# A change to a kernel

A Trainium2 kernel in Tile. Each change is traced through the code before it is run; then its result is given, and at the end why.

## The inputs

From the reference program:

~~~python
D_MODEL = 1024
BATCH = 1
SEQ = 256
DEPTH = 1
CHUNK = 64
D_SSM = D_MODEL // 2
SSM_GROUP = 16
N_GROUPS = D_SSM // SSM_GROUP
STATE = 64
N_HEADS = 8
HEAD_DIM = 64
D_ATTN = N_HEADS * HEAD_DIM
D_IN = D_SSM + 3 * D_ATTN
D_FF = 4 * D_MODEL
Q_BLOCK = 128
EPS = 1e-6
DT_MIN = 1e-3
DT_MAX = 1e-1
DEPTH_2 = 2
CONF_WIDTH = 512
CONF_KERNEL = 31
SC_WIDTH = 512
SC_KERNEL = 3
MLA_HEADS = 8
QK_NOPE = 64
QK_ROPE = 32
V_HEAD = 64
Q_LORA = 384
KV_LORA = 256
MLA_WIDTH = MLA_HEADS * V_HEAD
ROPE_THETA = 10000.0
N_BRANCH = 3
LN_EPS = 1e-5
RMS_EPS = 1e-6
DEEPNORM_ALPHA = (2 * DEPTH_2) ** 0.25
DEEPNORM_BETA = (8 * DEPTH_2) ** -0.25
ADA_SCALE = 0.5
IN_SIZES = (2 * CONF_WIDTH, CONF_WIDTH, 3 * SC_WIDTH, SC_WIDTH, Q_LORA, KV_LORA, QK_ROPE, MLA_WIDTH, N_BRANCH * D_MODEL)
D_IN_2 = 2 * CONF_WIDTH + CONF_WIDTH + 3 * SC_WIDTH + SC_WIDTH + Q_LORA + KV_LORA + QK_ROPE + MLA_WIDTH + N_BRANCH * D_MODEL
_drawn_inputs = setup_inputs
def setup_inputs(seed=0):
    out = dict(first_inputs(seed))
    for name, value in second_inputs(seed + 1).items():
        if name != "x":
            out[name + "_2"] = value
    return out
def setup_inputs(seed=0):
    import zlib
    import numpy as np
    out = dict(_drawn_inputs(seed))
    spreads = {}
    factors = {'norm_mix': 5.242,
     'A_re': 200.0,
     'A_im': 3.214,
     'log_dt': 3.423,
     'B_re': 4.565,
     'B_im': 4.572,
     'C_re': 4.59,
     'C_im': 4.588,
     'b_glu': 8.0,
     'b_gate': 8.0,
     'norm_mlp': 3.313,
     'norm_final': 2.754,
     'b_ada_2': 8.0,
     'conv_a_w_2': 3.494,
     'conv_a_b_2': 8.0,
     'ln_a_g_2': 8.0,
     'ln_a_b_2': 8.0,
     'w_a_out_2': 3.21,
     'q_norm_g_2': 8.0,
     'kv_norm_g_2': 8.0,
     'w_uq_2': 8.0,
     'w_ukv_2': 4.176,
     'w_c_out_2': 4.274}
    for name, (base, spread) in spreads.items():
        noise = np.random.default_rng([zlib.crc32(name.encode()), seed]).standard_normal(out[name].shape)
        drawn = base * np.exp(spread * noise) if base else spread * noise
        out[name] = __import__('jax').numpy.asarray(drawn.astype(out[name].dtype))
    for name, factor in factors.items():
        out[name] = (out[name] * factor).astype(out[name].dtype)
    return out
~~~

## The kernel

This version passes the check below. Parts that the changes do not touch are left out, as marked.

~~~python
import math
from contextlib import ExitStack
import numpy as np
import concourse.bass as bass
import concourse.tile as tile
from concourse import mybir
F32 = mybir.dt.float32
F32R = mybir.dt.float32r
I32 = mybir.dt.int32
AF = mybir.ActivationFunctionType
ALU = mybir.AluOpType
PSUM = bass.MemoryType.PSUM
ADD, SUB, MUL, MAX, MIN = ALU.add, ALU.subtract, ALU.mult, ALU.max, ALU.min
P = 128
T = 256
D = 1024
KT = 8
MAGIC = 1.5 * 2.0**23
# ... lines 19 to 22 left out
TWO_PI = 2.0 * math.pi
NLAYER = 2
def _cols(v):
    return np.ascontiguousarray(v.reshape(-1, P).T)
def _wblk(w, c0, c1, k0=0, k1=None):
    k1 = w.shape[0] if k1 is None else k1
    b = w[k0:k1, c0:c1].reshape((k1 - k0) // P, P, c1 - c0)
    return b.transpose(1, 0, 2).reshape(P, -1)
class Pack:
    def __init__(self):
        self.parts, self.at, self.n = [], {}, 0
    def add(self, name, a):
        a = np.asarray(a)
        a = a.reshape(P, -1)
        self.at[name] = (self.n, a.shape[1])
        self.n += a.shape[1]
        self.parts.append(a)
    def array(self):
        return np.ascontiguousarray(np.concatenate(self.parts, axis=1))
def layout(inp):
    g = {k: np.asarray(v) for k, v in inp.items()}
    arrays = {}
    x = g["x"][0]
    arrays["xT"] = np.ascontiguousarray(x.T.reshape(KT, P, T).transpose(1, 0, 2))
    def ssm(a):
        return a.reshape(16, 2 * 64).T
    p1 = Pack()
    p1.add("A_re", ssm(g["A_re"][0]))
    p1.add("A_im", ssm(g["A_im"][0]))
    p1.add("log_dt", ssm(np.broadcast_to(g["log_dt"][0][:, None], (32, 64))))
    p1.add("norm_mix", _cols(g["norm_mix"][0]))
    p1.add("iota", np.broadcast_to(np.arange(64, dtype=np.float32), (P, 64)))
    p1.add("c", _cols(g["c_2"][0]))
    p2, pb = Pack(), Pack()
    for n in ("B_re", "B_im"):
# ... lines 58 to 65 stand in the diff
    s = np.arange(T)[None, :]
    m05 = np.concatenate([(s[:, :P] < q), (s < q + P)], axis=1).astype(np.float32) * np.float32(0.5)
    pb.add("m05", m05)
    big = np.where(s - P <= q, 0.0, BIG).astype(np.float32)
    p2.add("big", big)
    d1 = np.zeros((P, 386), np.float32)
    d1[:, 128] = 1.0
    d1[:, 385] = 1.0
    pb.add("d1", d1)
    perm = np.zeros((P, P), np.float32)
    for m in range(P):
        i = m % 32
        if i < 16:
            perm[m + 16, m] = -1.0
        else:
            perm[m - 16, m] = 1.0
    p2.add("perm", perm)
    inv = (10000.0 ** (-np.arange(0, 32, 2, dtype=np.float64) / 32)).astype(np.float32)
    p2.add("inv", np.tile(inv, 8).reshape(P, 1))
    pb.add("b_gate", _cols(g["b_gate"][0]))
    pb.add("b_glu", _cols(g["b_glu"][0]))
    p2.add("norm_mlp", _cols(g["norm_mlp"][0]))
    p2.add("norm_final", _cols(g["norm_final"]))
    p3 = Pack()
    for l in range(NLAYER):
        p3.add(f"b_ada{l}", _cols(g["b_ada_2"][l]))
        p3.add(f"caw{l}", g["conv_a_w_2"][l].reshape(31, 4, P).transpose(2, 1, 0))
        p3.add(f"cab{l}", _cols(g["conv_a_b_2"][l]))
        p3.add(f"lag{l}", _cols(g["ln_a_g_2"][l]))
        p3.add(f"lab{l}", _cols(g["ln_a_b_2"][l]))
        p3.add(f"cbw{l}", g["conv_b_w_2"][l].reshape(3, 4, P).transpose(2, 1, 0))
        p3.add(f"qng{l}", _cols(g["q_norm_g_2"][l]))
        p3.add(f"kvg{l}", _cols(g["kv_norm_g_2"][l]))
        p3.add(f"lng{l}", _cols(g["ln_g_2"][l]))
        p3.add(f"lnb{l}", _cols(g["ln_b_2"][l]))
    packs = {"p1": p1, "pb": pb, "p2": p2, "p3": p3}
    for k, p in packs.items():
        arrays[k] = p.array()
    arrays["pos"] = np.ascontiguousarray(g["positions_2"])
    chunks = []
    def put(kind, kt, cols, a):
        assert a.shape == (P, kt * cols), (kind, a.shape, kt, cols)
        chunks.append((kind, kt, cols, a))
# ... lines 109 to 124 left out
    for l in range(NLAYER):
        wa = g["w_ada_2"][l]
        ada.append([("ada%d" % l, 1, 1024, _wblk(wa, 1024 * r, 1024 * r + 1024, P * k, P * k + P))
                    for r in range(3) for k in range(KT)])
    for i in range(32):
        put("ff1", 8, 128, _wblk(g["w_ff1"][0], 128 * i, 128 * i + 128))
        if i < 24:
            chunks.append(ada[0][i])
# ... lines 133 to 136 left out
    for l in range(NLAYER):
# ... lines 138 to 140 left out
        lat = np.concatenate([w[:, 3584:4224]] + [w[:, 4224:4256]] * 4, axis=1)
        colblk("lat", lat, 0, 768)
        colblk("cg", w, 4256, 4768)
        wq = g["w_uq_2"][l].reshape(384, 8, 96)
        wq = np.concatenate([wq[:, :, :64].reshape(384, 512), wq[:, :, 64:].reshape(384, 256)], axis=1)
        colblk("uq", wq, 0, 768, 256)
        wkv = g["w_ukv_2"][l].reshape(256, 8, 128)
        wkv = np.concatenate([wkv[:, :, :64].reshape(256, 512), wkv[:, :, 64:].reshape(256, 512)], axis=1)
        colblk("ukv", wkv, 0, 1024, 512)
        colblk("xb", w, 1536, 2048)
        colblk("gc", w, 2560, 3072)
        colblk("gb", w, 2048, 2560)
        colblk("bg", w, 3072, 3584)
        colblk("ag", w, 1024, 1536)
        for i in range(24):
            put("ml", 8, 128, _wblk(w, 4768 + 128 * i, 4896 + 128 * i))
            if l + 1 < NLAYER:
                chunks.append(ada[l + 1][i])
        for i in range(4):
            for n in ("w_a_out_2", "w_b_out_2", "w_c_out_2"):
                put("out", 4, 256, _wblk(g[n][l], 256 * i, 256 * i + 256))
        colblk("wo", g["w_o_2"][l], 0, 1024)
    meta, off, flat = [], 0, []
    for kind, kt, cols, a in chunks:
        meta.append((kind, kt, cols, off))
        flat.append(np.ascontiguousarray(a).reshape(-1))
        off += kt * cols * P
# ... lines 168 to 174 stand in the diff
        self.l_pool = es.enter_context(tc.tile_pool(name="wl", bufs=nsplit))
        self.nraw, self.nsplit = nraw, nsplit
        self.raw, self.hl = {}, {}
        self.n_dma = self.n_split = self.n_used = 0
    def load_to(self, n):
        while self.n_dma < min(n, len(self.meta)):
            i = self.n_dma
            kind, kt, cols, off = self.meta[i]
            F = kt * cols
            t = self.raw_pool.tile([P, F], F32, name=f"raw{i}", tag="raw")
            src = self.w[off:off + P * F].rearrange("(p f) -> p f", p=P)
            self.nc.sync.dma_start(t, src)
            self.raw[i] = t
            self.n_dma += 1
    def split_to(self, n):
        while self.n_split < min(n, len(self.meta)):
            i = self.n_split
            kind, kt, cols, _ = self.meta[i]
            self.n_split += 1
            if kind.startswith("ada"):
                continue
            self.load_to(i + 1)
            F = kt * cols
# ... lines 198 to 201 left out
            for a in range(0, F, step):
                s = slice(a, min(F, a + step))
                self.nc.scalar.copy(h[:, s], raw[:, s])
                self.nc.vector.tensor_tensor(l[:, s], raw[:, s], h[:, s].bitcast(F32), SUB)
            self.hl[i] = (h, l)
    def take(self, kind):
        i = self.n_used
        k, kt, cols, _ = self.meta[i]
# ... lines 210 to 215 left out
    def take_raw(self, kind):
        i = self.n_used
        assert self.meta[i][0] == kind, (i, self.meta[i], kind)
# ... lines 219 to 221 left out
    def ahead(self):
        cnt, j = 0, self.n_used
        while j < len(self.meta) and cnt < self.nsplit - 1:
            cnt += not self.meta[j][0].startswith("ada")
            j += 1
        lo = min([self.n_split] + list(self.raw))
        j = min(j, lo + self.nraw)
        self.split_to(j)
        lo = min([self.n_split] + list(self.raw))
        self.load_to(lo + self.nraw)
def program(nc, tc, aps, at, meta, out, dbg=None):
    with ExitStack() as es:
        _program(nc, tc, es, aps, at, meta, out, dbg or {})
def _program(nc, tc, es, aps, at, meta, out, dbg):
    V, A, G, PE = nc.vector, nc.scalar, nc.gpsimd, nc.tensor
    mm, act = PE.matmul, A.activation
    tt, ts, stt = V.tensor_tensor, V.tensor_scalar, V.scalar_tensor_tensor
    scan = V.tensor_tensor_scan
    const = es.enter_context(tc.tile_pool(name="const", bufs=1))
    hlp = es.enter_context(tc.tile_pool(name="hl", bufs=1))
    res = es.enter_context(tc.tile_pool(name="res", bufs=1))
    small = es.enter_context(tc.tile_pool(name="small", bufs=2))
    one = es.enter_context(tc.tile_pool(name="one", bufs=1))
    pmm = es.enter_context(tc.tile_pool(name="pmm", bufs=3, space=PSUM))
    psc = es.enter_context(tc.tile_pool(name="psc", bufs=2, space=PSUM))
    ptr = es.enter_context(tc.tile_pool(name="ptr", bufs=1, space=PSUM))
    pst = es.enter_context(tc.tile_pool(name="pst", bufs=1, space=PSUM))
    pada = es.enter_context(tc.tile_pool(name="pada", bufs=1, space=PSUM))
    uid = [0]
    def nm(s):
        uid[0] += 1
        return f"{s}_{uid[0]}"
    def debug(name, ap):
        if name in dbg:
            nc.sync.dma_start(dbg[name], ap)
    packs = {}
    def load_pack(pool, k):
        packs[k] = pool.tile([P, aps[k].shape[1]], F32, name="pk" + k)
        A.dma_start(packs[k], aps[k])
    def par(name):
        for k, t in packs.items():
            if name in at[k]:
                o, n = at[k][name]
                return t[:, o:o + n]
        raise KeyError(name)
    load_pack(const, "p1")
    xT = res.tile([P, KT, T], F32, name="xT", tag="resid")
    for q in range(2):
        nc.sync.dma_start(xT[:, 4 * q:4 * q + 4, :], aps["xT"][:, 4 * q:4 * q + 4, :])
    W = Weights(nc, tc, es, aps["w"], meta)
    W.load_to(2)
    b1s = ExitStack()
    b1 = b1s.enter_context(tc.tile_pool(name="b1", bufs=1))
    b1w = b1s.enter_context(tc.tile_pool(name="b1w", bufs=2))
    load_pack(b1, "pb")
    W.load_to(4)
    load_pack(const, "p2")
    ones = const.tile([P, P], F32, name="ones")
    ones32 = const.tile([P, 1], F32, name="ones32")
    halfpi = const.tile([P, 1], F32, name="halfpi")
    G.memset(ones, 1.0)
    G.memset(ones32, 1.0 / 32)
    G.memset(halfpi, math.pi / 2)
    ident = par("ident")
    tasks, deferred = [], []
    def defer(f, n=1):
        deferred.append([n, f])
    def tick():
# ... lines 290 to 295 left out
        for t in list(tasks):
            if next(t, StopIteration) is StopIteration:
                tasks.remove(t)
    def drain(gen=None):
        while (gen in tasks) if gen is not None else (tasks or deferred):
            tick()
    def mm3(ps, h, l, xh, xl, first, last):
        mm(ps, h, xh, start=first, stop=False)
        mm(ps, h, xl, start=False, stop=False)
        mm(ps, l, xh, start=False, stop=last)
    def hl_tiles(n, tag, pool=hlp):
        return (pool.tile([P, n, T], F32R, name=nm("H"), tag="H" + tag),
                pool.tile([P, n, T], F32R, name=nm("L"), tag="L" + tag))
    def mmtile():
        return pmm.tile([P, 2, T], F32, name=nm("mm"), tag="mm")
    def trtile():
        return ptr.tile([P, 512], F32, name=nm("tr"), tag="tr")
    def sctile():
        return psc.tile([P, 512], F32, name=nm("sc"), tag="sc")
# ... lines 315 to 318 left out
    def proj(kind, xh, xl, evac):
        ps = mmtile()
        ntile = 0
        while ntile < 2:
            h, l = W.take(kind)
            n = h.shape[1]
            for c in range(h.shape[2] // P):
                s = slice(c * P, c * P + P)
# ... lines 327 to 333 left out
    def rsqrt_n(a, n):
# ... lines 335 to 339 left out
        for _ in range(3):
            tt(t, cur, cur, MUL)
            stt(t, t, -0.5, a, MUL, MUL)
            stt(y, t, 1.5, cur, ADD, MUL)
# ... lines 344 to 347 left out
    def stat_mm(ps, src, k, n):
        nj = min(4, n)
        j = k % nj
        mm(ps[32 * j:32 * j + 32, :src.free_size()], ones[:, :32], src, start=k < nj, stop=k + nj >= n)
    def stat_rows(ps, parts):
        w = max(o for _, o in parts) + T
        sb = one.tile([P, 512], F32, name=nm("stsb"), tag="stsb")
        r = max(r for r, _ in parts)
        if len({r for r, _ in parts}) == 1:
            A.copy(sb[:r, :w], ps[:r, :w])
        else:
            for r, o in parts:
                A.copy(sb[:r, o:o + T], ps[:r, o:o + T])
        nar = trtile()
        i = 0
        for r, o in parts:
            for q in range(2):
                mm(nar[:, i:i + 1], sb[:r, o + q * P:o + q * P + P], ones32[:r, :], start=True, stop=True)
                i += 1
        return nar
    def bcast(cols):
        bs = []
        for i, c in enumerate(cols):
            b = one.tile([P, P], F32, name=nm("bc"), tag=f"bc{i}")
            ts(b, ones, c, None, MUL)
            bs.append(b)
        ps = trtile()
        for i, b in enumerate(bs):
            mm(ps[:, i * P:i * P + P], b, ident, start=True, stop=True)
        return ps
    def split_scaled(h, l, src, sc):
        act(h, src, AF.Copy, scale=sc)
        stt(l, src, sc, h.bitcast(F32), MUL, SUB)
    s5s = ExitStack()
    s5p = s5s.enter_context(tc.tile_pool(name="s5p", bufs=1))
    s5q = s5s.enter_context(tc.tile_pool(name="s5q", bufs=1))
    n16 = [P, 16]
    def t16(name):
        return s5p.tile(n16, F32, name=name)
    def exp_n(x, name):
        xc, k, r, p, o = (t16(name + c) for c in "xkrpo")
        ki = s5p.tile(n16, I32, name=name + "i")
        ts(xc, x, -87.0, 88.0, MAX, MIN)
        ts(k, xc, 1.0 / math.log(2.0), MAGIC, MUL, ADD)
        ts(k, k, MAGIC, None, SUB)
        stt(r, k, -0.693359375, xc, MUL, ADD)
        stt(r, k, 2.12194440e-4, r, MUL, ADD)
# ... lines 395 to 401 left out
    s5 = {}
    def s5_numbers():
        dt = exp_n(par("log_dt"), "ed")
        are, aim = par("A_re"), par("A_im")
        wr, wi, ph, r4x = (t16(n) for n in ("wr", "wi", "ph", "r4x"))
        tt(wr, are, dt, MUL)
        tt(wi, aim, dt, MUL)
        ts(ph, wi, 4.0 / TWO_PI, None, MUL)
        ts(r4x, wr, 4.0, None, MUL)
        s5["ph"] = ph
        s5["r4"] = exp_n(r4x, "e4")
        yield
        xr, xi = t16("xr"), t16("xi")
        ts(xr, wr, 1.0 / 256, -1.0, MUL, MAX)
        ts(xi, wi, 1.0 / 256, None, MUL)
        er, ei, t1, t2, t3 = (t16(n) for n in ("er", "ei", "e1", "e2", "e3"))
        pr, pi = t16("pr"), t16("pi")
        ts(pr, xr, 1.0 / 9, 1.0, MUL, ADD)
        ts(pi, xi, 1.0 / 9, None, MUL)
        for n in (8, 7, 6, 5, 4, 3, 2):
            stt(t1, xi, 1.0 / n, pi, MUL, MUL)
            stt(t2, xr, 1.0 / n, pr, MUL, MUL)
            stt(t3, xi, 1.0 / n, pr, MUL, MUL)
            stt(pi, xr, 1.0 / n, pi, MUL, MUL)
            stt(pr, t2, 1.0, t1, ADD, SUB)
            tt(pi, pi, t3, ADD)
        yield
        tt(t1, xr, pr, MUL)
        tt(t2, xi, pi, MUL)
        tt(er, t1, t2, SUB)
        tt(t1, xr, pi, MUL)
        tt(t2, xi, pr, MUL)
        tt(ei, t1, t2, ADD)
        for _ in range(8):
            ts(t3, er, 2.0, 2.0, MUL, ADD)
            tt(t2, ei, ei, MUL)
            stt(t1, er, 2.0, er, ADD, MUL)
            tt(er, t1, t2, SUB)
            tt(ei, t3, ei, MUL)
        yield
        d, cr, ci = t16("cd"), t16("cr"), t16("ci")
        tt(d, are, are, MUL)
        tt(t1, aim, aim, MUL)
        tt(d, d, t1, ADD)
        V.reciprocal(d, d)
        tt(t1, er, are, MUL)
        tt(t2, ei, aim, MUL)
        tt(cr, t1, t2, ADD)
        tt(t1, ei, are, MUL)
        tt(t2, er, aim, MUL)
        tt(ci, t1, t2, SUB)
# ... lines 453 to 562 stand in the diff
    n_gen = s5_numbers()
    next(n_gen)
    sqst = sttile()
    for k in range(KT):
        split_scaled(xh[:, k, :], xl[:, k, :], xT[:, k, :], gm[:, k:k + 1])
        if k % 2:
            next(n_gen, None)
    W.split_to(2)
    for _ in n_gen:
# ... lines 572 to 578 stand in the diff
            for q in (2 * p, 2 * p + 1):
                sq = small.tile([P, 2, T], F32, name=nm("sq"), tag="sq")
                act(sq, xT[:, 2 * q:2 * q + 2, :], AF.Square)
                sqs.append((q, sq))
            yield
            for q, sq in sqs:
                for c in range(2):
                    stat_mm(sqst, sq[:, c, :], 2 * q + c, KT)
        yield
        nar = stat_rows(sqst, [(P, 0)])
        a = col(2)
        ts(a, nar[:, 0:2], 1.0 / D, EPS, MUL, ADD)
        V.tensor_copy(rn, rsqrt_n(a, 2))
# ... lines 592 to 614 stand in the diff
    kT = [b1.tile([P, T], F32, name=f"kT{i}", tag=f"kT{i}") for i in range(4)]
    qT = [b1.tile([P, T], F32, name=f"qT{i}", tag=f"qT{i}") for i in range(4)]
    vt = b1.tile([P, 2, 512], F32, name="vt")
    def evac_r(dst):
        cnt = [0]
        def f(ps):
            i = cnt[0]
            cnt[0] += 1
            for c in range(2):
                tt(dst[2 * i + c], ps[:, c, :], Rm, MUL)
# ... lines 625 to 631 stand in the diff
    vps = [mmtile().rearrange("p a b -> p (a b)") for _ in range(2)]
    for part in range(4):
        h, l = W.take("v")
        for t in range(2):
            s = slice(t * P, t * P + P)
            for k in range(2):
                kk = 2 * part + k
                mm(vps[t], xh[:, kk, s], h[:, k, :], start=kk == 0, stop=False)
                mm(vps[t], xl[:, kk, s], h[:, k, :], start=False, stop=False)
                mm(vps[t], xh[:, kk, s], l[:, k, :], start=False, stop=kk == KT - 1)
        W.ahead()
        if part < 3:
            tick()
    for t in range(2):
        act(vt[:, t, :], vps[t], AF.Copy, scale=rn[:, t:t + 1])
    tick()
# ... lines 648 to 654 stand in the diff
        G.memset(f[:, 385:386], 0.0)
    yah, yal = [], []
    def attn1():
        st = {}
        def scores(h):
            ps = sctile()
            s, i = slice(64 * (h % 2), 64 * (h % 2) + 64), h // 2
            mm(ps[:, 0:128], qT[i][s, 0:128], kT[i][s, 0:128], start=True, stop=True)
            mm(ps[:, 128:384], qT[i][s, 128:256], kT[i][s, :], start=True, stop=True)
            be = b1w.tile([P, 384], F32, name=nm("be"), tag="abe")
            act(be, ps[:, 0:384], AF.Tanh, scale=1.0 / 16)
            F = Fb[h % 2]
            stt(be, be, 1.0, par("m05"), ADD, MUL)
            ts(F[:, 0:128], be[:, 0:128], -1.0, 1.0, MUL, ADD)
            ts(F[:, 129:385], be[:, 128:384], -1.0, 1.0, MUL, ADD)
            pp = b1w.tile([P, 386], F32, name=nm("pp"), tag="app")
            scan(pp[:, ::-1], F[:, ::-1], par("d1")[:, ::-1], 0.0, MUL, ADD)
            tt(be[:, 0:128], be[:, 0:128], pp[:, 1:129], MUL)
            tt(be[:, 128:384], be[:, 128:384], pp[:, 130:386], MUL)
            st[h] = be
        def trans(h):
            w = st[h]
            wT = b1w.tile([P, 384], F32, name=nm("wT"), tag="awT", bufs=3)
            ps = sctile()
            for b in range(3):
                PE.transpose(ps[:, b * P:b * P + P], w[:, b * P:b * P + P], ident)
            A.copy(wT, ps[:, 0:384])
            st[h] = wT
        def av(h):
            wT = st.pop(h)
            if h % 2 == 0:
                st["o"] = trtile()
            ps = st["o"]
            o = slice(64 * (h % 2), 64 * (h % 2) + 64)
            d = slice(64 * h, 64 * h + 64)
            mm(ps[o, 0:128], vt[:, 0, d], wT[:, 0:128], start=True, stop=True)
            mm(ps[o, 128:256], vt[:, 0, d], wT[:, 128:256], start=True, stop=False)
            mm(ps[o, 128:256], vt[:, 1, d], wT[:, 256:384], start=False, stop=True)
            if h % 2:
                i = h // 2
                yah.append(b1.tile([P, T], F32R, name=f"yah{i}", tag=f"kT{i}"))
                yal.append(b1.tile([P, T], F32R, name=f"yal{i}", tag=f"qT{i}"))
                A.copy(yah[i], ps[:, :T])
                tt(yal[i], ps[:, :T], yah[i].bitcast(F32), SUB)
        for i in range(10):
            if i < 8:
                scores(i)
            if 1 <= i < 9:
                trans(i - 1)
            if i >= 3 and i % 2:
# ... lines 705 to 770 stand in the diff
    hbl = b1.tile([P, 4], F32, name="hbl")
    ts(hbg, par("b_gate"), 0.5, None, MUL)
    ts(hbl, par("b_glu"), 0.5, None, MUL)
    cnt_g = [0]
    def evac_gate(ps):
        i = cnt_g[0]
        cnt_g[0] += 1
        t = b1w.tile([P, 2, T], F32, name=nm("gt"), tag="gt")
# ... lines 779 to 787 stand in the diff
    for i in range(8):
        proj("gate", xh, xl, evac_gate)
    drain(at1)
    drain(s5g)
    debug("ya", yah[1].bitcast(F32))
    s5s.close()
    b1m = b1s.enter_context(tc.tile_pool(name="b1m", bufs=2))
    ysh, ysl = hl_tiles(4, "ys", b1m)
    cnt_l = [0]
    def evac_glu(ps):
        i = cnt_l[0]
        cnt_l[0] += 1
        t = b1w.tile([P, 2, T], F32, name=nm("gt"), tag="gt")
        for c in range(2):
            o = 2 * i + c
            act(t[:, c, :], ps[:, c, :], AF.Tanh, bias=hbl[:, o:o + 1], scale=0.5)
        s = slice(2 * i, 2 * i + 2)
        stt(t, t, 1.0, g2[:, s, :], ADD, MUL)
        split_scaled(ysh[:, s, :], ysl[:, s, :], t, 0.25)
    for _ in range(2):
        proj("glu", gh, gl, evac_glu)
    debug("ys", ysh.bitcast(F32))
    mh, ml = hl_tiles(KT, "8")
    for i in range(4):
        s = slice(2 * i, 2 * i + 2)
        t = b1w.tile([P, 2, T], F32, name=nm("gt"), tag="gt")
        t2 = b1m.tile([P, 2, T], F32, name=nm("gt2"), tag="gt2")
        def ev_a(ps, t=t, i=i):
            stt(t, gth[:, 8 + 2 * i:10 + 2 * i, :], 1.0, ps, ADD, MUL)
        def ev_s(ps, t=t, t2=t2, s=s):
            stt(t2, gth[:, s, :], 1.0, ps, ADD, MUL)
            tt(t, t, t2, ADD)
# ... lines 820 to 823 left out
    packs.pop("pb")
# ... lines 825 to 827 left out
    h1 = mp.tile([P, KT, T], F32, name="h1")
    nh, nl = hl_tiles(KT, "n", mp)
    hidh, hidl = hl_tiles(32, "hid", mp)
    RS = mp.tile([P, T], F32, name="RS")
    gml = par("norm_mlp")
    sqs = sttile()
    cnt_o = [0]
    def square_later(sqst, src, i):
        sq = small.tile([P, 2, T], F32, name=nm("sq"), tag="sq")
        act(sq, src, AF.Square)
        def later():
            for c in range(2):
                stat_mm(sqst, sq[:, c, :], 2 * i + c, KT)
        defer(later)
    def evac_out(ps):
        i = cnt_o[0]
        cnt_o[0] += 1
        s = slice(2 * i, 2 * i + 2)
# ... lines 846 to 849 left out
    for _ in range(4):
        proj("wout", mh, ml, evac_out)
    debug("h1", h1)
    load_pack(const, "p3")
    def mlp_stats():
        yield
        yield
        nar = stat_rows(sqs, [(P, 0)])
        a, b = col(2), col(2, "b")
        ts(a, nar[:, 0:2], 1.0 / D, EPS, MUL, ADD)
        V.reciprocal(b, a)
        yield
        ps = bcast([b[:, 0:1], b[:, 1:2]])
        A.copy(RS, ps[:, :T])
    ada = [const.tile([P, 24], F32, name=f"ada{l}") for l in range(NLAYER)]
    crep = const.tile([P, KT, 32], F32, name="crep")
    ca = small.tile([P, KT], F32, name="cact", tag="cact")
    act(ca, par("c"), AF.Tanh, scale=0.5)
    stt(ca, ca, 1.0, par("c"), ADD, MUL)
    ts(ca, ca, 0.5, None, MUL)
    V.tensor_copy(crep, ca.unsqueeze(2).broadcast_to([P, KT, 32]))
    ada_st = {"n": 0}
    def ada_step(l):
        i = ada_st["n"]
        ada_st["n"] = (i + 1) % 24
        r, k = divmod(i, KT)
        raw = W.take_raw(f"ada{l}")
        if k == 0:
            ada_st["ps"] = pada.tile([P, T], F32, name=nm("ada"), tag="ada")
        ps = ada_st["ps"]
        for j in range(4):
            mm(ps[32 * j:32 * j + 32, :], crep[:, k, :], raw[:, T * j:T * j + T], start=k == 0, stop=k == KT - 1)
        if k == KT - 1:
            sb = one.tile([P, T], F32, name=nm("adasb"), tag="adasb")
            A.copy(sb, ps)
            def later():
                tp = trtile()
                for b in range(2):
                    PE.transpose(tp[:, b * P:b * P + P], sb[:, b * P:b * P + P], ident)
                v = lambda ap: ap[:, 8 * r:8 * r + 8].rearrange("p (j b) -> p b j", b=2)
                tt(v(ada[l]), tp[:, :T].rearrange("p (b j s) -> p b j s", b=2, s=32)[:, :, :, 0],
                   v(par(f"b_ada{l}")), ADD)
# ... lines 892 to 896 left out
    V.tensor_copy(identr, ident)
    V.tensor_copy(bigr, par("big"))
    def rope_tables(pool):
        pi = pool.tile([P, T], I32, name="posi", tag="r")
        A.dma_start(pi, aps["pos"].broadcast_to([P, T]))
        an, k, ab = (pool.tile([P, T], F32, name=n, tag=g) for n, g in (("ang", "q"), ("angk", "q"), ("anga", "r")))
        V.tensor_copy(an, pi)
        ts(an, an, par("inv"), None, MUL)
        ts(k, an, 1.0 / TWO_PI, MAGIC, MUL, ADD)
        ts(k, k, MAGIC, None, SUB)
        c1 = 6.28125
        c2 = float(np.float32(round((TWO_PI - c1) * 2**22) / 2.0**22))
        c3 = TWO_PI - c1 - c2
        for c in (c1, c2, c3):
            stt(an, k, -c, an, MUL, ADD)
        ts(an, an, 3.1415925, -3.1415925, MIN, MAX)
        stt(ab, an, -1.0, an, MUL, MAX)
        act(sinr, an, AF.Sin)
        act(cosr, ab, AF.Sin, bias=halfpi, scale=-1.0)
    rope_tables(mw)
    tasks.append(mlp_stats())
    cnt_f = [0]
    def evac_ff1(ps):
        i = cnt_f[0]
        cnt_f[0] += 1
        s = slice(2 * i, 2 * i + 2)
# ... lines 923 to 925 left out
        act(q, r, AF.Square)
        V.tensor_copy(hidh[:, s, :], q)
        tt(hidl[:, s, :], q, hidh[:, s, :].bitcast(F32), SUB)
    nada = 0
    for i in range(16):
        ps = mmtile()
        for c in range(2):
            h, l = W.take("ff1")
            for k in range(KT):
                mm3(ps[:, c, :], h[:, k, :], l[:, k, :], nh[:, k, :], nl[:, k, :], k == 0, k == KT - 1)
# ... lines 936 to 942 left out
    h2 = res.tile([P, KT, T], F32, name="h2", tag="resid")
    sqf = sttile()
    for i in range(4):
        ps = mmtile()
        for c in range(2):
            for kc in range(4):
                h, l = W.take("ff2")
                for k in range(KT):
                    kk = 8 * kc + k
                    mm3(ps[:, c, :], h[:, k, :], l[:, k, :], hidh[:, kk, :], hidl[:, kk, :], kk == 0, kk == 31)
# ... lines 953 to 955 left out
        s = slice(2 * i, 2 * i + 2)
        t = mw.tile([P, 2, T], F32, name=nm("r"), tag="r")
        tt(t, ps, RS.unsqueeze(1).broadcast_to([P, 2, T]), MUL)
# ... lines 959 to 961 left out
    drain()
    debug("h2", h2)
    uh, ul = hl_tiles(KT, "8")
    s1, ga = col(KT, "s1"), col(KT, "ga")
    stt(s1, ada[0][:, 8:16], 1.0, par("norm_final"), ADD, MUL)
    ts(ga, par("norm_final"), ALPHA, None, MUL)
    nar = stat_rows(sqf, [(P, 0)])
    a = col(2)
    ts(a, nar[:, 0:2], 1.0 / D, EPS, MUL, ADD)
    y = rsqrt_n(a, 2)
    ps = bcast([y[:, 0:1], y[:, 1:2]])
    RF = small.tile([P, T], F32, name="RF", tag="RF")
    A.copy(RF, ps[:, :T])
    for k in range(KT):
        t = mw.tile([P, T], F32, name=nm("t"), tag="q")
        sh = ada[0][:, k:k + 1]
        stt(t, h2[:, k, :], s1[:, k:k + 1], RF, MUL, MUL)
        act(uh[:, k, :], t, AF.Identity, bias=sh)
        stt(ul[:, k, :], t, sh, uh[:, k, :].bitcast(F32), ADD, SUB)
    xa = h2
    for k in range(KT):
        stt(xa[:, k, :], h2[:, k, :], ga[:, k:k + 1], RF, MUL, MUL)
    ms.close()
    debug("xa", xa)
    for l in range(NLAYER):
# ... lines 987 to 994 left out
        def counted(f):
            cnt = [0]
            def g(ps):
                i = cnt[0]
                cnt[0] += 1
                f(ps, i, slice(2 * i, 2 * i + 2))
# ... lines 1001 to 1004 left out
        G.memset(apad[:, :, 0:30], 0.0)
        cw = lp.tile([P, 4, 31], F32, name=nm("cw"))
        ts(cw, par(f"caw{l}").rearrange("p (c k) -> p c k", k=31), 0.5, None, MUL)
        def half_tanh(dst):
            return counted(lambda ps, i, s: act(dst[:, s, :], ps, AF.Tanh, scale=0.5))
        ev = half_tanh(tha)
        for _ in range(2):
            proj("a2", uh, ul, ev)
        ev = counted(lambda ps, i, s: stt(apad[:, s, 30:286], tha[:, s, :], 1.0, ps, ADD, MUL))
        for _ in range(2):
# ... lines 1015 to 1017 left out
        def conv_a():
            n = 0
            for ct in range(4):
                o = CC[:, ct, 0, :]
                ts(o, apad[:, ct, 30:286], cw[:, ct, 30:31], par(f"cab{l}")[:, ct:ct + 1], MUL, ADD)
                for k in range(30):
                    stt(o, apad[:, ct, k:k + T], cw[:, ct, k:k + 1], o, MUL, ADD)
                    n += 1
                    if n % 4 == 0:
                        yield
                act(CC[:, ct, 1, :], o, AF.Square)
            yield
# ... lines 1030 to 1032 left out
            yield
            nar = stat_rows(st, [(P, 0), (P, T)])
            r4 = ln_cols(nar, 512)
            yield
            while not ready:
                yield
            ps = bcast(r4)
            RM = lp.tile([P, 512], F32, name=nm("RM"), tag="RM")
            A.copy(RM, ps)
            for hf in range(2):
                s = slice(2 * hf, 2 * hf + 2)
                b2 = lambda o: RM[:, o:o + T].unsqueeze(1).broadcast_to([P, 2, T])
                z, w = CC[:, s, 0, :], CC[:, s, 1, :]
                tt(z, z, b2(0), MUL)
                tt(z, z, b2(T), SUB)
                for ct in (2 * hf, 2 * hf + 1):
                    ts(CC[:, ct, 0, :], CC[:, ct, 0, :], par(f"lag{l}")[:, ct:ct + 1],
                       par(f"lab{l}")[:, ct:ct + 1], MUL, ADD)
                act(w, z, AF.Tanh, scale=0.5)
                yield
                stt(w, w, 1.0, z, ADD, MUL)
                tt(w, w, ags[:, s, :], MUL)
                split_scaled(yah2[:, s, :], yal2[:, s, :], w, 0.25)
        def ln_cols(nar, n):
# ... lines 1057 to 1059 left out
            stt(b, a[:, 2:4], LN_EPS, b, ADD, SUB)
# ... lines 1061 to 1064 left out
        kvhl = t4("kv", F32R)
# ... lines 1066 to 1068 left out
        def f_lat(ps, i, s):
            for c in range(2):
                t = 2 * i + c
                src = ps[:, c, :]
                if t == 5:
                    A.copy(kpe, src)
# ... lines 1075 to 1088 left out
        for _ in range(3):
# ... lines 1090 to 1113 left out
        for _ in range(2):
# ... lines 1115 to 1125 left out
        for _ in range(3):
# ... lines 1127 to 1156 left out
        def attn2():
            t1 = wtile("acc")
# ... lines 1159 to 1167 left out
            def scores(h):
# ... lines 1169 to 1186 left out
                ri = col(2, "ri")
# ... lines 1188 to 1231 left out
        for _ in range(2):
# ... lines 1233 to 1242 left out
        for _ in range(2):
            proj("gc", uh, ul, ev)
        ev = counted(lambda ps, i, s: tt(yb[:, s, :], ps, yb[:, s, :], MUL))
        for _ in range(2):
# ... lines 1247 to 1255 left out
        for _ in range(2):
            proj("bg", uh, ul, ev)
        ev = twice_silu(ags)
        for _ in range(2):
# ... lines 1260 to 1275 left out
        drain()
# ... lines 1277 to 1307 left out
        for _ in range(4):
            proj("wo", mh, ml_, ev)
        drain()
        nar = stat_rows(str_, [(P, 0), (P, T)])
        ps = bcast(ln_cols(nar, D))
# ... lines 1313 to 1348 left out
def kernel(**inputs):
    import concourse.bacc as bacc
    from concourse.bass_utils import run_bass_kernel_spmd
    arrays, at, meta = layout(inputs)
# ... lines 1353 to 1363 left out
~~~

## The check

Each version is built for the chip and then run in the instruction-level simulator with its race detector on. The run must end, and the outputs must be finite and agree with the reference within bounds. A version can fail by a data race, a semaphore race, a deadlock, NaN or inf, wrong values, a read of memory that it has not written, or a refusal by the build. The simulator fills memory that was never written with NaN and refuses most reads of bytes that still belong to an earlier tile. Tile gives a tile its slot at its first write; tiles of one tag take their slots in the order in which the code first writes them, while other ready work may be reordered; a deadlock over slots is found when the kernel is built.

## Change 1, to the kernel above

~~~diff
--- before.py
+++ after.py
@@ -58,8 +58,7 @@
         pb.add(n, g[n][0].reshape(16, P, 16).transpose(1, 0, 2))
     for n in ("C_re", "C_im"):
         pb.add(n, g[n][0].transpose(0, 2, 1).reshape(16, P, 16).transpose(1, 0, 2))
-    dsk = g["D_skip"][0].reshape(16, 32).T
-    pb.add("D", np.broadcast_to(dsk[None], (4, 32, 16)).reshape(P, 16))
+    pb.add("D", _cols(g["D_skip"][0]))
     p2.add("ident", np.eye(P, dtype=np.float32))
     pb.add("ident32", np.tile(np.eye(32, dtype=np.float32), (4, 1)))
     q = np.arange(P)[:, None]
@@ -168,7 +167,7 @@
     arrays["w"] = np.concatenate(flat)
     return arrays, {k: p.at for k, p in packs.items()}, meta
 class Weights:
-    def __init__(self, nc, tc, es, w, meta, nraw=6, nsplit=4):
+    def __init__(self, nc, tc, es, w, meta, nraw=5, nsplit=3):
         self.nc, self.w, self.meta = nc, w, meta
         self.raw_pool = es.enter_context(tc.tile_pool(name="wraw", bufs=nraw))
         self.h_pool = es.enter_context(tc.tile_pool(name="wh", bufs=nsplit))
@@ -453,110 +452,91 @@
         tt(cr, cr, d, MUL)
         tt(ci, ci, d, MUL)
         s5["coef"] = (cr, ci)
-        ar = t16("a1r")
-        ts(ar, er, 1.0, None, ADD)
-        pw = {1: (ar, ei)}
+        pr, pi = PW
+        V.memset(pr[:, :, 0], 1.0)
+        V.memset(pi[:, :, 0], 0.0)
+        ts(pr[:, :, 1], er, 1.0, None, ADD)
+        V.tensor_copy(pi[:, :, 1], ei)
         for n, (u, v) in ((2, (1, 1)), (3, (2, 1)), (4, (2, 2))):
-            qr, qi = t16(f"a{n}r"), t16(f"a{n}i")
-            tt(t1, pw[u][0], pw[v][0], MUL)
-            tt(t2, pw[u][1], pw[v][1], MUL)
-            tt(qr, t1, t2, SUB)
-            tt(t1, pw[u][0], pw[v][1], MUL)
-            tt(t2, pw[u][1], pw[v][0], MUL)
-            tt(qi, t1, t2, ADD)
-            pw[n] = (qr, qi)
-        s5["pw"] = pw
-    Zs = [[s5p.tile([P, 4, 4, 32], F32, name=f"Z{c}{i}") for c in "ri"] for i in range(2)]
-    Hs = [s5p.tile([P, 4, 5, 32], F32, name=f"Hc{c}") for c in "ri"]
-    MT = s5p.tile([P, 4, P], F32, name="MT")
-    DI = s5p.tile([P, 4, 32], F32, name="DI")
-    for z in Zs[0] + Zs[1] + Hs + [MT]:
+            tt(t1, pr[:, :, u], pr[:, :, v], MUL)
+            tt(t2, pi[:, :, u], pi[:, :, v], MUL)
+            tt(pr[:, :, n], t1, t2, SUB)
+            tt(t1, pr[:, :, u], pi[:, :, v], MUL)
+            tt(t2, pi[:, :, u], pr[:, :, v], MUL)
+            tt(pi[:, :, n], t1, t2, ADD)
+        ts(nPi, pi, -1.0, None, MUL)
+    PW = [s5p.tile([P, 16, 5], F32, name=f"PW{c}") for c in "ri"]
+    nPi = s5p.tile([P, 16, 5], F32, name="nPWi")
+    Zs = [s5p.tile([P, 2, 4, 4, 32], F32, name=f"Z{i}") for i in range(2)]
+    Hs = [s5p.tile([P, 2, 4, 5, 32], F32, name=f"Hc{i}") for i in range(2)]
+    KTs = [s5p.tile([P, 4, P], F32, name=f"KT{i}") for i in range(2)]
+    for z in Zs + Hs + KTs:
         G.memset(z, 0.0)
-    def masked(t, j):
-        return [(slice(0, 64), t[0:64, :, j, 0:16]), (slice(64, 128), t[64:128, :, j, 16:32])]
     def v16(name, q):
         return par(name).rearrange("p (t c) -> p t c", c=16)[:, 4 * q:4 * q + 4, :]
-    gt = G.tensor_tensor
-    def s5_phase(q):
+    rot = {}
+    def s5_phase():
+        sh = [P, 16, 64]
+        nsin, cosT = (s5p.tile(sh, F32, name=n) for n in ("nsin", "cosT"))
+        tt(nsin, s5["ph"].unsqueeze(2).broadcast_to(sh), par("iota").unsqueeze(1).broadcast_to(sh), MUL)
+        ts(cosT, nsin, MAGIC, MAGIC, ADD, SUB)
+        tt(nsin, nsin, cosT, SUB)
+        stt(cosT, nsin, -1.0, nsin, MUL, MAX)
+        w = 6.2831845
+        act(nsin, nsin, AF.Sin, scale=-w)
+        act(cosT, cosT, AF.Sin, bias=halfpi, scale=-w)
+        rot.update(cos=cosT, nsin=nsin)
+    TE = G
+    def s5_tables(q):
+        gt = TE.tensor_tensor
         sl = slice(4 * q, 4 * q + 4)
-        sh = [P, 4, 64]
-        fr, kk = s5q.tile(sh, F32, name=nm("fr"), tag="fr"), s5q.tile(sh, F32, name=nm("kk"), tag="kk")
-        cosT, nsin, D0 = (s5q.tile(sh, F32, name=nm(n), tag=n) for n in ("cosT", "nsin", "D0"))
-        tt(fr, s5["ph"][:, sl].unsqueeze(2).broadcast_to(sh), par("iota").unsqueeze(1).broadcast_to(sh), MUL)
-        ts(kk, fr, MAGIC, MAGIC, ADD, SUB)
-        tt(fr, fr, kk, SUB)
-        stt(kk, fr, -1.0, fr, MUL, MAX)
-        w = 6.2831845
-        act(nsin, fr, AF.Sin, scale=-w)
-        act(cosT, kk, AF.Sin, bias=halfpi, scale=-w)
-        V.tensor_copy(D0, s5["r4"][:, sl].unsqueeze(2).broadcast_to(sh))
-        V.memset(D0[:, :, 0:1], 0.0)
-        return cosT, nsin, D0
-    def cmul(q, ar, ai, br, bi, outr, outi):
-        sh = [P, 4, 16]
-        u = [s5q.tile(sh, F32, name=nm("cm"), tag=f"cm{i}") for i in range(4)]
-        bc = lambda ap: ap[:, 4 * q:4 * q + 4].unsqueeze(2).broadcast_to(sh)
-        ar, ai = bc(ar), bc(ai)
-        gt(u[0], ar, br, MUL)
-        gt(u[1], ai, bi, MUL)
-        gt(u[2], ar, bi, MUL)
-        gt(u[3], ai, br, MUL)
-        for s, o in outr:
-            gt(o, u[0][s], u[1][s], SUB)
-        for s, o in outi:
-            gt(o, u[2][s], u[3][s], ADD)
-    def spread(t, j, src):
-        for s, o in masked(t, j):
-            G.tensor_scalar(o, src[s], 1.0, 1.0, MUL, MUL)
-    def s5_in(q):
-        Zr, Zi = Zs[q % 2]
-        sh = [P, 4, 16]
-        cr, ci = s5["coef"]
-        Br, Bi = (s5q.tile(sh, F32, name=nm("Bb"), tag=n) for n in ("Bbr", "Bbi"))
-        full = slice(0, P)
-        cmul(q, cr, ci, v16("B_re", q), v16("B_im", q), [(full, Br)], [(full, Bi)])
-        spread(Zr, 3, Br)
-        spread(Zi, 3, Bi)
-        for j in (2, 1, 0):
-            a = s5["pw"][3 - j]
-            cmul(q, a[0], a[1], Br, Bi, masked(Zr, j), masked(Zi, j))
-    def s5_out(q):
-        Hr, Hi = Hs
-        Cr, Ci = v16("C_re", q), v16("C_im", q)
-        spread(Hr, 0, Cr)
-        spread(Hi, 0, Ci)
-        for n in (1, 2, 3, 4):
-            a = s5["pw"][n]
-            cmul(q, a[0], a[1], Cr, Ci, masked(Hr, n), masked(Hi, n))
-        gt(DI, par("ident32").unsqueeze(1).broadcast_to([P, 4, 32]),
-           par("D")[:, 4 * q:4 * q + 4].unsqueeze(2).broadcast_to([P, 4, 32]), MUL)
+        c16 = lambda ap: ap[:, sl].unsqueeze(2).broadcast_to([P, 4, 16])
+        Bb = s5q.tile([P, 2, 4, 16], F32, name=nm("Bb"), tag="Bb")
+        cr, ci = (c16(x) for x in s5["coef"])
+        Br, Bi, Cr, Ci = (v16(n, q) for n in ("B_re", "B_im", "C_re", "C_im"))
+        def tmp(n):
+            return [s5q.tile([P, 4, n, 16], F32, name=nm("cm"), tag=f"cm{i}") for i in range(2)]
+        u, v = (t[:, :, 0, :] for t in tmp(5))
+        gt(u, cr, Br, MUL)
+        gt(v, ci, Bi, MUL)
+        gt(Bb[:, 0], u, v, SUB)
+        u, v = (t[:, :, 0, :] for t in tmp(5))
+        gt(u, cr, Bi, MUL)
+        gt(v, ci, Br, MUL)
+        gt(Bb[:, 1], u, v, ADD)
+        def prod(out, n, p1, x1, p2, x2, op):
+            sh = [P, 4, n, 16]
+            u, v = (t[:, :, 0:n, :] for t in tmp(5))
+            bp = lambda p: p[:, sl, 0:n].unsqueeze(3).broadcast_to(sh)
+            bx = lambda x: x.unsqueeze(2).broadcast_to(sh)
+            gt(u, bp(p1), bx(x1), MUL)
+            gt(v, bp(p2), bx(x2), MUL)
+            for h in range(2):
+                s = slice(64 * h, 64 * h + 64)
+                gt(out[s, :, :, 16 * h:16 * h + 16], u[s], v[s], op)
+        Z, H = Zs[q % 2], Hs[q % 2]
+        prod(Z[:, 0], 4, PW[0], Bb[:, 0], PW[1], Bb[:, 1], SUB)
+        prod(Z[:, 1], 4, PW[0], Bb[:, 1], PW[1], Bb[:, 0], ADD)
+        prod(H[:, 0], 5, PW[0], Cr, PW[1], Ci, SUB)
+        prod(H[:, 1], 5, nPi, Cr, PW[0], Ci, SUB)
     def s5_pe_tables(q):
-        Zr, Zi = Zs[q % 2]
-        Hr, Hi = Hs
-        BT = []
-        for z in (Zr, Zi):
+        Z, H, KT = Zs[q % 2], Hs[q % 2], KTs[q % 2]
+        BT = s5q.tile([P, 2, 4, P], F32, name=nm("BT"), tag="BT")
+        for c in range(2):
             ps = trtile()
             for i in range(4):
-                PE.transpose(ps[:, i * P:i * P + P], z[:, i, :, :].rearrange("p j c -> p (j c)"), ident)
-            o = s5q.tile([P, 4, P], F32, name=nm("BT"), tag=f"BT{len(BT)}")
-            A.copy(o.rearrange("p t c -> p (t c)"), ps)
-            BT.append(o)
-        nZi = s5q.tile([P, 4, 32], F32, name=nm("nZi"), tag="nZi")
-        ts(nZi, Zi[:, :, 3, :], -1.0, None, MUL)
-        ps = trtile()
-        pv = ps.rearrange("p (t c) -> p t c", t=4)
+                PE.transpose(ps[:, i * P:i * P + P], Z[:, c, i].rearrange("p n c -> p (n c)"), ident)
+            A.copy(BT[:, c].rearrange("p t c -> p (t c)"), ps)
+        ps = sctile()
+        for c in range(2):
+            for i in range(4):
+                mm(ps[32 * i:32 * i + 32, 0:P], Z[:, c, i, 0, :], H[:, c, i, 0:4, :].rearrange("p n c -> p (n c)"),
+                   start=c == 0, stop=c == 1)
+        kv = ps[:, 0:P].rearrange("p (n c) -> p n c", n=4)
         for i in range(4):
-            for part, (lz, rh) in enumerate(((Zr[:, i, 3, :], Hr), (nZi[:, i, :], Hi))):
-                for j in range(4):
-                    mm(ps[32 * j:32 * j + 32, i * P + 32 * j:i * P + P], lz,
-                       rh[:, i, 0:4 - j, :].rearrange("p f c -> p (f c)"), start=part == 0, stop=part == 1)
-        for j in range(4):
-            s = slice(32 * j, 32 * j + 32)
-            e = A.copy if j % 2 else V.tensor_copy
-            e(MT[s, :, 32 * j:P], pv[s, :, 32 * j:P])
-        for j in range(4):
-            s = slice(32 * j, 32 * j + 32)
-            tt(MT[s, :, s], MT[s, :, s], DI[s], ADD)
+            s = slice(32 * i, 32 * i + 32)
+            A.copy(KT[s, 1:4, s], kv[s, 1:4, :])
+            stt(KT[s, 0, s], par("ident32")[s], par("D")[s, q:q + 1], kv[s, 0, :], MUL, ADD)
         return BT
     xh, xl = hl_tiles(KT, "8")
     gm = par("norm_mix")
@@ -572,7 +552,6 @@
         pass
     rn = b1.tile([P, 2], F32, name="rn_mix")
     Rm = b1.tile([P, T], F32, name="R_mix")
-    Rj = b1.tile([P, 64], F32, name="Rj")
     def mix_stats():
         for p in range(2):
             sqs = []
@@ -592,23 +571,22 @@
         yield
         ps = bcast([rn[:, 0:1], rn[:, 1:2]])
         A.copy(Rm, ps[:, :T])
-        for j in range(4):
-            s = slice(32 * j, 32 * j + 32)
-            V.tensor_copy(Rj[s, :], Rm[s, j::4])
     mix = mix_stats()
     tasks.append(mix)
-    U = b1.tile([P, 16, 64], F32, name="U", tag="U")
-    Uv = U.rearrange("p (c j) m -> p c j m", j=4)
+    uT = b1.tile([P, 4, T], F32, name="uT")
+    U = s5p.tile([P, 16, 64], F32, name="U")
+    Uv = U.rearrange("p (q i) m -> p q i m", i=4)
     cnt_u = [0]
     def evac_u(ps):
         pr = cnt_u[0]
         cnt_u[0] += 1
-        psv = ps.rearrange("p c (m j) -> p c j m", j=4)
-        for jt in range(4):
+        s = slice(2 * pr, 2 * pr + 2)
+        tt(uT[:, s, :], ps, Rm.unsqueeze(1).broadcast_to([P, 2, T]), MUL)
+        uv = uT[:, s, :].rearrange("p q (m j) -> p q j m", j=4)
+        for i in range(4):
             for j in range(4):
-                o = Uv[32 * j:32 * j + 32, 2 * pr:2 * pr + 2, jt, :]
-                i = psv[32 * jt:32 * jt + 32, :, j, :]
-                (A.copy if (jt + j) % 2 else V.tensor_copy)(o, i)
+                o = Uv[32 * (3 - j):32 * (3 - j) + 32, s, i, :]
+                A.copy(o, uv[32 * i:32 * i + 32, :, j, :])
     for _ in range(2):
         proj("u", xh, xl, evac_u)
     drain(mix)
@@ -625,7 +603,6 @@
         return f
     fk, fq = evac_r(kT), evac_r(qT)
     proj("k", xh, xl, fk)
-    tt(U, U, Rj.unsqueeze(1).broadcast_to([P, 16, 64]), MUL)
     proj("k", xh, xl, fk)
     proj("q", xh, xl, fq)
     proj("q", xh, xl, fq)
@@ -648,7 +625,6 @@
     debug("q", qT[1])
     debug("k", kT[1])
     debug("v", vt)
-    debug("U", U)
     Fb = [b1.tile([P, 386], F32, name=f"Fb{i}") for i in range(2)]
     for f in Fb:
         G.memset(f[:, 128:129], 0.0)
@@ -705,66 +681,57 @@
                 av(i - 3)
                 av(i - 2)
             yield
-    g2 = U.rearrange("p (q t) m -> p q (t m)", t=4)
+    g2 = uT
     gh, gl = hl_tiles(4, "g", b1)
     def s5_run():
-        sh = [P, 4, 64]
-        fl = lambda z: z.rearrange("p t m -> p (t m)")
+        sh = [P, 2, 4, 64]
         for q in range(4):
-            s = slice(4 * q, 4 * q + 4)
-            cosT, nsin, D0 = s5_phase(q)
+            sl = slice(4 * q, 4 * q + 4)
+            cosq = rot["cos"][:, sl].unsqueeze(1).broadcast_to(sh)
+            nsin = rot["nsin"][:, sl]
+            D0 = s5q.tile([P, 4, 64], F32, name=nm("D0"), tag="D0")
+            V.tensor_copy(D0, s5["r4"][:, sl].unsqueeze(2).broadcast_to([P, 4, 64]))
+            V.memset(D0[:, :, 0:1], 0.0)
+            BT = s5_pe_tables(q)
+            H, KT = Hs[q % 2], KTs[q % 2]
             yield
-            BT = s5_pe_tables(q)
-            Hr, Hi = Hs
-            yield
-            ps = sctile()
-            pv = ps.rearrange("p (c t m) -> p c t m", c=2, m=64)
+            pv = sctile().rearrange("p (c t m) -> p c t m", c=2, m=64)
             for c in range(2):
                 for i in range(4):
-                    mm(pv[:, c, i, :], BT[c][:, i, :], U[:, 4 * q + i, :], start=True, stop=True)
-            a, b, c, d = (s5q.tile(sh, F32, name=nm("sa"), tag=f"sa{i}") for i in range(4))
-            tt(a, pv[:, 0], cosT, MUL)
-            tt(b, pv[:, 1], nsin, MUL)
-            tt(c, pv[:, 1], cosT, MUL)
-            tt(d, pv[:, 0], nsin, MUL)
-            tt(a, a, b, SUB)
-            tt(c, c, d, ADD)
-            zr, zi = (s5q.tile(sh, F32, name=nm("sz"), tag=f"sz{i}") for i in range(2))
-            scan(fl(zr), fl(D0), fl(a), 0.0, MUL, ADD)
-            scan(fl(zi), fl(D0), fl(c), 0.0, MUL, ADD)
-            Xr, Xi = (s5q.tile(sh, F32, name=nm("X"), tag=f"X{i}") for i in range(2))
-            V.memset(Xr[:, :, 0:1], 0.0)
-            V.memset(Xi[:, :, 0:1], 0.0)
-            m0, m1 = slice(0, 63), slice(1, 64)
-            tt(a[:, :, m0], zr[:, :, m0], cosT[:, :, m0], MUL)
-            tt(b[:, :, m0], zi[:, :, m0], nsin[:, :, m0], MUL)
-            tt(c[:, :, m0], zr[:, :, m0], nsin[:, :, m0], MUL)
-            tt(d[:, :, m0], zi[:, :, m0], cosT[:, :, m0], MUL)
-            tt(Xr[:, :, m1], a[:, :, m0], b[:, :, m0], ADD)
-            tt(Xi[:, :, m1], c[:, :, m0], d[:, :, m0], SUB)
+                    mm(pv[:, c, i, :], BT[:, c, i, :], U[:, 4 * q + i, :], start=True, stop=True)
+            a, b, z = (s5q.tile(sh, F32, name=nm("sa"), tag=f"sa{i}") for i in range(3))
+            tt(a, pv, cosq, MUL)
+            tt(b[:, 0], pv[:, 1], nsin, MUL)
+            tt(b[:, 1], pv[:, 0], nsin, MUL)
+            tt(a[:, 0], a[:, 0], b[:, 0], SUB)
+            tt(a[:, 1], a[:, 1], b[:, 1], ADD)
+            fl = lambda z: z.rearrange("p t m -> p (t m)")
+            for c in range(2):
+                scan(fl(z[:, c]), fl(D0), fl(a[:, c]), 0.0, MUL, ADD)
+            tt(a, z, cosq, MUL)
+            tt(b[:, 0], z[:, 1], nsin, MUL)
+            tt(b[:, 1], z[:, 0], nsin, MUL)
+            tt(a[:, 0], a[:, 0], b[:, 0], ADD)
+            tt(a[:, 1], a[:, 1], b[:, 1], SUB)
             yield
-            yield
-            yT = s5q.tile([P, T], F32, name=nm("yT"), tag="yT")
-            yv = yT.rearrange("p (m f) -> p f m", f=4)
-            py = sctile().rearrange("p (t m) -> p t m", m=64)
-            for i in range(4):
-                mm(py[:, i, :], Hr[:, i, 1:5, :].rearrange("p f c -> p (f c)"), Xr[:, i, :], start=True, stop=False)
-                mm(py[:, i, :], Hi[:, i, 1:5, :].rearrange("p f c -> p (f c)"), Xi[:, i, :], start=False, stop=False)
-                mm(py[:, i, :], MT[:, i, :], U[:, 4 * q + i, :], start=False, stop=True)
-            for jt in range(4):
-                for f in range(4):
-                    (A.copy if (jt + f) % 2 else V.tensor_copy)(
-                        yv[32 * jt:32 * jt + 32, f, :], py[32 * f:32 * f + 32, jt, :])
-            if q < 3:
-                s5_out(q + 1)
+            py = sctile()[:, 0:T].rearrange("p (f m) -> p f m", m=64)
+            uv = uT[:, q, :].rearrange("p (m j) -> p j m", j=4)
+            for n in range(4):
+                mm(py[:, n:4, :], KT[:, n, :], uv[:, 0:4 - n, :], start=n == 0, stop=False)
+            for f in range(4):
+                for c in range(2):
+                    for i in range(4):
+                        mm(py[32 * i:32 * i + 32, f, 1:64], H[:, c, i, f + 1, :], a[:, c, i, 0:63],
+                           start=False, stop=c == 1)
             if q < 2:
-                s5_in(q + 2)
-            y, g = yT, g2[:, q, :]
-            act(g, y, AF.Square)
+                s5_tables(q + 2)
+            y, g = py.rearrange("p f m -> p m f"), g2[:, q, :]
+            gv = g.rearrange("p (m f) -> p m f", f=4)
+            act(gv, y, AF.Square)
             ts(g, g, 0.044715, 1.0, MUL, ADD)
-            tt(g, g, y, MUL)
+            tt(gv, gv, y, MUL)
             act(g, g, AF.Tanh, scale=math.sqrt(2.0 / math.pi))
-            stt(g, g, 1.0, y, ADD, MUL)
+            stt(gv, gv, 1.0, y, ADD, MUL)
             split_scaled(gh[:, q, :], gl[:, q, :], g, 0.5)
     gth = b1.tile([P, 16, T], F32, name="gth")
     hbg = b1.tile([P, 16], F32, name="hbg")
@@ -779,9 +746,9 @@
         tt(t, ps, Rm.unsqueeze(1).broadcast_to([P, 2, T]), MUL)
         for c in range(2):
             act(gth[:, 2 * i + c, :], t[:, c, :], AF.Tanh, bias=hbg[:, 2 * i + c:2 * i + c + 1], scale=0.5)
-    s5_in(0)
-    s5_out(0)
-    s5_in(1)
+    s5_phase()
+    s5_tables(0)
+    s5_tables(1)
     at1, s5g = attn1(), s5_run()
     tasks.append(at1)
     tasks.append(s5g)
~~~

### Trace

1. The diff by hunk.
   - Pack `D` becomes `_cols(...)`, [128, 4].
   - `Weights` defaults drop to `nraw=5, nsplit=3`.
   - `s5_numbers` writes powers into `PW`/`nPi`. New `Zs`, `Hs`, `KTs` come in pairs indexed by `q % 2`. `s5_phase` covers all 16 tiles, `s5_tables` runs on GpSimd, and `s5_pe_tables` builds `BT` and `KT` in tags `tr` and `sc`.
   - `Rj` and its copies go.
   - `uT` is new in `b1`, and `U` moves to `s5p`. `evac_u` now multiplies by `Rm` and fills `U` from `uT`.
   - The later `tt(U, U, Rj...)` and `debug("U", U)` go.
   - `g2 = uT`, and `s5_run` is rewritten with one `py` bank holding every output.
   - The start calls become `s5_phase()`, `s5_tables(0)`, `s5_tables(1)`.

2. `D`: channel 128q+p sits at [p, q]. The read `par("D")[s, q:q+1]` takes one value per partition on s=32i..32i+31. `ident32[s]` is a 32x32 identity, so the D term lands on the diagonal of `KT[s, 0, s]`. The stt has one PSUM tensor, `kv[s, 0, :]`, and everything starts on the same quadrant. This is sound.

3. `Weights`: `W.load_to(4)` asks for 4 raw slots of 5. `split_to(2)` needs 2 of 3. `ahead` counts at most `nsplit - 1` = 2 split chunks, then bounds `j` by `lo + self.nraw`. Nothing printed asks for more slots than exist.

4. Powers: are `PW` and `nPi` bound before use? Both are assigned before `n_gen = s5_numbers()`, so the closure finds them. Slots 0 and 1 are written by the memsets, the ts and the copy. n=2,3,4 read (1,1), (2,1), (2,2), all written earlier. `nPi` is written last and covers all five.

5. Table maths. `prod(Z[:, 0], 4, ...)` gives Re(aⁿB) and `Z[:, 1]` gives the imaginary part. `H[:, 0]` is Re(aⁿC), while `H[:, 1]` = nPi·Cr − pr·Ci = −Im(aⁿC). In `kv`, ZrHr + Zi·H1 = Re(C aⁿ B). `U` puts sample j in partition block 3−j, and Z's block n holds aⁿ, so n=3−j agrees. Output patterns such as `out[s, :, :, 16h:16h+16]` are [64, 4, 5, 16], three free dims. GpSimd touches SBUF only.

6. Rotation. First stage: a0 = p0·cos − p1·nsin and a1 = p1·cos + p0·nsin, the old `a` and `c`. Back-rotation: a0 = z0·cos + z1·nsin and a1 = z1·cos − z0·nsin. The old Xi had the other sign, and `H[:, 1]` now carries the minus. The shift by one chunk comes from `a[:, c, i, 0:63]` into columns 1:64. The values agree.

7. PSUM flags in `py`. The n=0 matmul has start=True over 128 partitions x 256 columns, setting all bits. n=1..3 write `py[:, n:4, :]` from `uv[:, 0:4 - n, :]`, adding K_n·u_{f−n}. The H matmuls (M=32, K=128) add in quadrant i, all in one row tile. Column m=0 never gets stop=True. The Trainium skill says `last_mm` has no observable effect on hardware, so there its sum is complete. In `kv`, c=0 starts in each of four quadrants. All i start before c=1, and different quadrants do not clear each other.

8. Reuse. `s5_tables(q + 2)` rewrites `Zs[q % 2]` and `Hs[q % 2]` after the matmuls reading them are traced, so the dependency is recorded. `g2[:, q, :]` overwrites `uT[:, q, :]` after the `uv` matmuls. `U` in `s5p` has its last read in `s5_run`, before `s5s.close()`, while `g2` stays in `b1` for `evac_glu`. The inner local `KT` hides the constant 8 only in functions that do not use the constant.

9. Space. `s5p` was Z 8192 + H 5120 + MT 2048 + DI 512 + powers 448 = 16320. It becomes 960 + 8192 + 10240 + 4096 + U 4096 + tables 8192 = 35776. `s5q` goes from 20480 to 1024 + 512 + 2560 + 4096 + 6144 = 14336. `b1` loses about 304. If chunks are 1024 words, weights lose 4096 + 8192 = 12288. Net is about +720 bytes per partition. The full total cannot be formed from the printed lines.

10. `evac_u` and `Rm`. The new line is `tt(uT[:, s, :], ps, Rm.unsqueeze(1)..., MUL)`. Who writes `Rm` first? Only `A.copy(Rm, ps[:, :T])`, the last statement of `mix_stats`. Its steps:
    - tick 1: squares for p=0, then yield.
    - tick 2: stat matmuls, squares for p=1, yield.
    - tick 3: stat matmuls, then the `yield` after the loop.
    - tick 4: `stat_rows`, `rsqrt_n`, `rn`, then `yield`.
    - tick 5: `bcast`, `A.copy(Rm, ...)`.

    So five ticks are needed. `tasks.append(mix)` stands directly before `evac_u`, and no tick lies between it and the first `proj("u", ...)`. `drain(mix)` comes only after both u projections.

11. How many ticks does a projection give? The tail of `proj` (lines 327 to 333) is left out. The visible `v` loop ticks once per `W.take`. A u chunk of 8 x 128 would give two takes per `proj`. At that rate, evacuation 0 comes after about 2 ticks and evacuation 1 after about 4. Both precede tick 5. If the evacuation were deferred by one tick, the first would still be early.

12. Could the old code have depended on `Rm` here? No. The old `evac_u` copied raw `ps`, and the scaling used `Rj` after `drain(mix)`, beside the first k evacuation. That removed line was what kept `Rm` out of the u evacuations, and `drain(mix)` did not move up with the multiply.

13. Consequence. Dependencies follow the traced order, so a read traced before the tile's first write gets no producer to wait for. The multiply would read bytes never written, or still another tile's. That falls under an unwritten read, before any NaN reaches an output. It does not depend on the schedule if the tick count holds.

14. Weighing. The algebra, reuse and operand forms hold as printed, and space moves little. The fault met first is the read of `Rm` in `evac_u` before `mix_stats` writes it. The doubt is the unseen tick count inside `proj`, with a small remainder for the memory total. The forecast is a read of unwritten memory at the first u evacuation.

Verdict before the run: it reads memory that it has not written, or goes out of bounds (chance of passing: 20 in 100).

### Result

The version read memory that it had not written, or went out of bounds.

~~~text
RuntimeError: Attempt to read data for sbuf tensor R_mix_375 (id: 61) accessed memory that's uninitialized
~~~

## Why change 1 failed

Another version passed the same check. Against the failing version:

~~~diff
--- before.py
+++ after.py
@@ -572,7 +572,8 @@
         ps = bcast([rn[:, 0:1], rn[:, 1:2]])
         A.copy(Rm, ps[:, :T])
     mix = mix_stats()
-    tasks.append(mix)
+    for _ in mix:
+        pass
     uT = b1.tile([P, 4, T], F32, name="uT")
     U = s5p.tile([P, 16, 64], F32, name="U")
     Uv = U.rearrange("p (q i) m -> p q i m", i=4)
@@ -589,7 +590,6 @@
                 A.copy(o, uv[32 * i:32 * i + 32, :, j, :])
     for _ in range(2):
         proj("u", xh, xl, evac_u)
-    drain(mix)
     kT = [b1.tile([P, T], F32, name=f"kT{i}", tag=f"kT{i}") for i in range(4)]
     qT = [b1.tile([P, T], F32, name=f"qT{i}", tag=f"qT{i}") for i in range(4)]
     vt = b1.tile([P, 2, 512], F32, name="vt")
@@ -722,7 +722,7 @@
                 for c in range(2):
                     for i in range(4):
                         mm(py[32 * i:32 * i + 32, f, 1:64], H[:, c, i, f + 1, :], a[:, c, i, 0:63],
-                           start=False, stop=c == 1)
+                           start=False, stop=f == 3 and c == 1)
             if q < 2:
                 s5_tables(q + 2)
             y, g = py.rearrange("p f m -> p m f"), g2[:, q, :]
~~~

The message names `R_mix`, the tile `Rm`. Its only writer is `A.copy(Rm, ps[:, :T])`, the last statement of `mix_stats`, reached on the generator's fifth resumption. `tasks.append(mix)` only queues it. The changed `evac_u` now runs `tt(uT[:, s, :], ps, Rm.unsqueeze(1)...)` inside the two u projections, while `drain(mix)` follows them. At least one such multiply is therefore traced before the copy. Tile orders accesses as traced, so that read has no producer to wait for. The reader is likely the first u evacuation, since the message does not name the instruction.

In the passing kernel `evac_u` copied raw `ps`; `Rm` reached `U` through `Rj`, in a multiply traced after `drain(mix)`.

The repair's `for _ in mix: pass` traces all of `mix_stats`, including the `Rm` write, before any u projection. That is a cure, and it makes the removed `drain(mix)` unneeded. The changed `stop` flag has no bearing on this message.

The deciding rule, that a tile must be written before a read in traced order, comes from the code and the message. By the code, a chip would scale u by stale SBUF bytes, so it would be harmed too (not run).

The trace in hindsight. Step 10 decided it, with step 12 naming the lost protection: five resumptions before `A.copy(Rm, ...)`, and the multiply traced ahead of `drain(mix)`. The space figures of step 9 recount correctly: 16320 to 35776, 20480 to 14336, net +720 bytes under its assumed 1024-word chunks.

One detail of step 11 is false, without effect on the forecast. Step 11 says that the `v` loop ticks once per `W.take`; it guards the tick with `if part < 3`, so its four takes give three ticks, and the fourth tick follows the evacuation. That makes the early read no less likely. 

Step 11 rested on a guess: the ticks and evacuation inside `proj` are left out, as is the u chunk shape. The result settles that an unwritten read occurs, not the exact tick rate. The other version's pass also settles, for build and simulator, the space doubt of step 9 and the table algebra of steps 5 and 6, which it leaves unchanged.

To carry over. When a scaling moves into a projection's evacuation, count the resumptions that the generator writing the scale needs, and check that its write is traced before that evacuation rather than after it.
